# Sync queue: modulation-weight loads moved three pairs behind the main weight loads, with the stream routine rewritten

A Trainium2 kernel in raw Bass, reviewed for correctness before it was run.

## The reference

~~~python
import jax, jax.numpy as jnp
from jax import lax
import numpy as np
import jax
import jax.numpy as jnp
D_MODEL = 2048
BATCH = 1
SEQ = 512
DEPTH = 1
D_MIX = D_MODEL
WIDTH_A = D_MIX // 2
WIDTH_B = D_MIX - WIDTH_A
CHUNK = 128
HEADS_A = 8
DH_A = WIDTH_A // HEADS_A
HEADS_B = 16
DH_B = WIDTH_B // HEADS_B
Q_BLOCK = 128
EPS = 1e-6
SPLIT_SIZES = (WIDTH_A, WIDTH_A, WIDTH_A, WIDTH_B, WIDTH_B, WIDTH_B, WIDTH_B, HEADS_B)
D_IN = sum(SPLIT_SIZES)
def _split_points(sizes):
    pts, acc = [], 0
    for s in sizes[:-1]:
        acc += s
        pts.append(acc)
    return pts
def rms_norm(x, g):
    xf = x.astype(jnp.float32)
    y = xf * lax.rsqrt(jnp.mean(xf * xf, axis=-1, keepdims=True) + EPS)
    return (y * g.astype(jnp.float32)).astype(x.dtype)
def layer_norm(x, g, b):
    xf = x.astype(jnp.float32)
    mu = jnp.mean(xf, axis=-1, keepdims=True)
    xc = xf - mu
    var = jnp.mean(xc * xc, axis=-1, keepdims=True)
    y = xc * lax.rsqrt(var + EPS) * g.astype(jnp.float32) + b.astype(jnp.float32)
    return y.astype(x.dtype)
def chunked_spatial_gating(u, v, ln_g, ln_b, w_s, b_s):
    bsz, s, _ = v.shape
    n = s // CHUNK
    v = layer_norm(v, ln_g, ln_b)
    vc = v.reshape(bsz, n, CHUNK, HEADS_A, DH_A)
    causal = jnp.tril(jnp.ones((CHUNK, CHUNK), dtype=bool))
    w = jnp.where(causal[None], w_s, jnp.zeros_like(w_s))
    mixed = jnp.einsum('hts,bnshd->bnthd', w, vc) + b_s.T[None, None, :, :, None]
    return u * mixed.reshape(bsz, s, WIDTH_A)
def forgetting_attention(q, k, v, f_logit, b_f):
    bsz, s, _ = q.shape
    nb = s // Q_BLOCK
    to_heads = lambda t: t.reshape(bsz, s, HEADS_B, DH_B).transpose(0, 2, 1, 3)
    q, k, v = to_heads(q), to_heads(k), to_heads(v)
    log_f = jax.nn.log_sigmoid(f_logit.astype(jnp.float32) + b_f.astype(jnp.float32))
    F = jnp.cumsum(log_f, axis=1).transpose(0, 2, 1)
    qb = q.reshape(bsz, HEADS_B, nb, Q_BLOCK, DH_B).transpose(2, 0, 1, 3, 4)
    Fb = F.reshape(bsz, HEADS_B, nb, Q_BLOCK).transpose(2, 0, 1, 3)
    k_pos = jnp.arange(s)
    scale = DH_B ** -0.5
    def block(args):
        qi, Fi, i = args
        q_pos = i * Q_BLOCK + jnp.arange(Q_BLOCK)
        logits = jnp.einsum('bhqd,bhkd->bhqk', qi, k).astype(jnp.float32) * scale
        logits = logits + (Fi[..., :, None] - F[..., None, :])
        logits = jnp.where(q_pos[:, None] >= k_pos[None, :], logits, -jnp.inf)
        p = jax.nn.softmax(logits, axis=-1)
        return jnp.einsum('bhqk,bhkd->bhqd', p.astype(v.dtype), v)
    out = lax.map(block, (qb, Fb, jnp.arange(nb)))
    return out.transpose(1, 0, 3, 2, 4).reshape(bsz, s, WIDTH_B)
def first_inputs(seed: int = 0) -> dict:
    key = jax.random.key(seed)
    ks = jax.random.split(key, 16)
    f32 = jnp.float32
    nrm = lambda k, shape: jax.random.normal(k, shape, dtype=f32)
    row_scale = (1.0 / jnp.sqrt(jnp.arange(1, CHUNK + 1, dtype=f32)))[None, None, :, None]
    b_f = jnp.linspace(1.0, 5.0, HEADS_B, dtype=f32)[None, :] + 0.1 * nrm(ks[11], (DEPTH, HEADS_B))
    return {
        "x": nrm(ks[0], (BATCH, SEQ, D_MODEL)),
        "c": nrm(ks[1], (BATCH, D_MODEL)),
        "norm_g": 1.0 + 0.1 * nrm(ks[2], (DEPTH, D_MODEL)),
        "w_ada": nrm(ks[3], (DEPTH, D_MODEL, 3 * D_MODEL)) * D_MODEL ** -0.5,
        "b_ada": 0.01 * nrm(ks[4], (DEPTH, 3 * D_MODEL)),
        "w_in": nrm(ks[5], (DEPTH, D_MODEL, D_IN)) * D_MODEL ** -0.5,
        "ln_v_g": 1.0 + 0.1 * nrm(ks[6], (DEPTH, WIDTH_A)),
        "ln_v_b": 0.01 * nrm(ks[7], (DEPTH, WIDTH_A)),
        "w_s": nrm(ks[8], (DEPTH, HEADS_A, CHUNK, CHUNK)) * row_scale,
        "b_s": 1.0 + 0.1 * nrm(ks[9], (DEPTH, HEADS_A, CHUNK)),
        "b_f": b_f,
        "w_out": nrm(ks[10], (DEPTH, D_MIX, D_MODEL)) * D_MIX ** -0.5,
        "final_g": 1.0 + 0.1 * nrm(ks[12], (D_MODEL,)),
    }
def first_block(x, c, norm_g, w_ada, b_ada, w_in, ln_v_g, ln_v_b, w_s, b_s, b_f, w_out, final_g):
    cond = jax.nn.silu(c)
    pts = _split_points(SPLIT_SIZES)
    for l in range(DEPTH):
        mod = cond @ w_ada[l] + b_ada[l]
        shift, scale, gate = jnp.split(mod, 3, axis=-1)
        h = rms_norm(x, norm_g[l]) * (1.0 + scale[:, None, :]) + shift[:, None, :]
        z = h @ w_in[l]
        u_a, v_a, g_a, q_b, k_b, v_b, g_b, f_b = jnp.split(z, pts, axis=-1)
        y_a = chunked_spatial_gating(jax.nn.gelu(u_a, approximate=False),
                                     jax.nn.gelu(v_a, approximate=False),
                                     ln_v_g[l], ln_v_b[l], w_s[l], b_s[l]) * jax.nn.silu(g_a)
        y_b = forgetting_attention(q_b, k_b, v_b, f_b, b_f[l]) * jax.nn.silu(g_b)
        y = jnp.concatenate([y_a, y_b], axis=-1) @ w_out[l]
        x = x + gate[:, None, :] * y
    return rms_norm(x, final_g)
DEPTH_2 = 2
GRID_W = 64
CTX_LEN = 256
GLA_HEADS = 4
GLA_DK = 256
GLA_DV = 256
GLA_KEY_W = GLA_HEADS * GLA_DK
GLA_VAL_W = GLA_HEADS * GLA_DV
GLA_GATE_RANK = 16
GLA_TAU = 16.0
GLA_CHUNK = 64
CONV_W = D_MODEL // 2
CONV_K = 3
POOL_W = D_MODEL
POOL_WINDOWS = (2, 4, 8, 16)
POOL_GROUP = POOL_W // len(POOL_WINDOWS)
E_SIZES = (GLA_KEY_W, GLA_VAL_W, GLA_GATE_RANK, GLA_GATE_RANK, GLA_KEY_W, GLA_VAL_W,
           CONV_W, CONV_W, CONV_W, CONV_W)
E_IN = sum(E_SIZES)
E_STATE_COLS = GLA_KEY_W + GLA_VAL_W + 2 * GLA_GATE_RANK
E_MIX = GLA_VAL_W + CONV_W
O_IN = 2 * POOL_W
LN_EPS = 1e-5
def layer_norm_2(x, g, b):
    xf = x.astype(jnp.float32)
    mu = jnp.mean(xf, axis=-1, keepdims=True)
    var = jnp.mean(jnp.square(xf - mu), axis=-1, keepdims=True)
    return ((xf - mu) * lax.rsqrt(var + LN_EPS)).astype(x.dtype) * g + b
def rms_norm_2(x, g):
    xf = x.astype(jnp.float32)
    return xf * lax.rsqrt(jnp.mean(jnp.square(xf), axis=-1, keepdims=True) + LN_EPS) * g.astype(jnp.float32)
def modulation(cond, w, b, n):
    m = jax.nn.silu(cond) @ w[:, :n * D_MODEL] + b[:n * D_MODEL]
    return jnp.split(m, n, axis=-1)
def split_cols(h, sizes):
    idx = [int(i) for i in np.cumsum(sizes)[:-1]]
    return jnp.split(h, idx, axis=-1)
def to_heads(t, d):
    bn, L, _ = t.shape
    return t.reshape(bn, L, -1, d).transpose(0, 2, 1, 3)
def from_heads(t):
    bn, H, L, d = t.shape
    return t.transpose(0, 2, 1, 3).reshape(bn, L, H * d)
def flip_seq(t):
    return jnp.flip(t, axis=2)
def gate_log(r, w, b):
    return jax.nn.log_sigmoid((r @ w + b).astype(jnp.float32)) / GLA_TAU
def gla_chunked(q, k, v, log_a, s0):
    bn, H, L, _ = q.shape
    dv = v.shape[-1]
    C = GLA_CHUNK
    nc = L // C
    def to_chunks(t):
        return jnp.moveaxis(t.astype(jnp.float32).reshape(bn, H, nc, C, t.shape[-1]), 2, 0)
    lower = np.tril(np.ones((C, C), dtype=bool))[:, :, None]
    def step(s, inp):
        qc, kc, vc, lac = inp
        g = jnp.cumsum(lac, axis=-2)
        diff = g[..., :, None, :] - g[..., None, :, :]
        decay = jnp.exp(jnp.where(lower, diff, -jnp.inf))
        scores = jnp.einsum('bhik,bhjk,bhijk->bhij', qc, kc, decay)
        o = (jnp.einsum('bhij,bhjv->bhiv', scores, vc)
             + jnp.einsum('bhik,bhkv->bhiv', qc * jnp.exp(g), s))
        g_last = g[..., -1:, :]
        s_new = (jnp.exp(g_last)[..., 0, :, None] * s
                 + jnp.einsum('bhjk,bhjv->bhkv', kc * jnp.exp(g_last - g), vc))
        return s_new, o
    s_fin, o = lax.scan(step, s0, (to_chunks(q), to_chunks(k), to_chunks(v), to_chunks(log_a)))
    o = jnp.moveaxis(o, 0, 2).reshape(bn, H, L, dv)
    return o, s_fin
def gla_final_state(k, v, log_a):
    g = jnp.cumsum(log_a, axis=-2)
    return jnp.einsum('bhtk,bhtv->bhkv', k * jnp.exp(g[..., -1:, :] - g), v)
def context_states(hs, w_gf, b_gf, w_gb, b_gb):
    k, v, rf, rb = split_cols(hs, E_SIZES[:4])
    k = to_heads(k, GLA_DK).astype(jnp.float32)
    v = to_heads(v, GLA_DV).astype(jnp.float32)
    la_f = to_heads(gate_log(rf, w_gf, b_gf), GLA_DK)
    la_b = to_heads(gate_log(rb, w_gb, b_gb), GLA_DK)
    s_f = gla_final_state(k, v, la_f)
    s_b = gla_final_state(flip_seq(k), flip_seq(v), flip_seq(la_b))
    return s_f, s_b
def conv3_centred(x, w):
    zero = jnp.zeros_like(x[..., :1, :])
    x_prev = jnp.concatenate([zero, x[..., :-1, :]], axis=-2)
    x_next = jnp.concatenate([x[..., 1:, :], zero], axis=-2)
    return w[0] * x_prev + w[1] * x + w[2] * x_next
def centred_window_mean(x, window, axis):
    L = x.shape[axis]
    xf = jnp.moveaxis(x, axis, 0).astype(jnp.float32)
    cs = jnp.concatenate([jnp.zeros_like(xf[:1]), jnp.cumsum(xf, axis=0)], axis=0)
    t = np.arange(L)
    lo = np.clip(t - window // 2, 0, L)
    hi = np.clip(t + window - window // 2, 0, L)
    cnt = (hi - lo).astype(np.float32).reshape((L,) + (1,) * (xf.ndim - 1))
    mean = (cs[hi] - cs[lo]) / cnt
    return jnp.moveaxis(mean, 0, axis).astype(x.dtype)
def even_mixer(h, s0_f, s0_b, w_gf, b_gf, w_gb, b_gb, gla_norm_w, conv_w, w_out, grid):
    bn, L, _ = h.shape
    k, v, rf, rb, q, gate_b, a_b, a_c, a_x, gate_a = split_cols(h, E_SIZES)
    qh = to_heads(q * (GLA_DK ** -0.5), GLA_DK)
    kh = to_heads(k, GLA_DK)
    vh = to_heads(v, GLA_DV)
    la_f = to_heads(gate_log(rf, w_gf, b_gf), GLA_DK)
    la_b = to_heads(gate_log(rb, w_gb, b_gb), GLA_DK)
    o_f, s_f = gla_chunked(qh, kh, vh, la_f, s0_f)
    o_b, s_b = gla_chunked(flip_seq(qh), flip_seq(kh), flip_seq(vh), flip_seq(la_b), s0_b)
    o = rms_norm_2(o_f + flip_seq(o_b), gla_norm_w)
    y_b = from_heads(o).astype(h.dtype) * jax.nn.silu(gate_b)
    u = (a_c * a_x).reshape(bn, grid[0], grid[1], CONV_W)
    u = conv3_centred(u, conv_w).reshape(bn, L, CONV_W)
    y_a = a_b * u * jax.nn.silu(gate_a)
    return jnp.concatenate([y_b, y_a], axis=-1) @ w_out, s_f, s_b
def odd_mixer(h, w_pool, pool_scale, w_out, grid):
    bn, L, _ = h.shape
    xp, gate = jnp.split(h, 2, axis=-1)
    xg = xp.reshape(bn, grid[0], grid[1], POOL_W)
    groups = jnp.split(xg, len(POOL_WINDOWS), axis=-1)
    z = jnp.stack([centred_window_mean(g, w, 1) - g for g, w in zip(groups, POOL_WINDOWS)], axis=-2)
    z = jnp.einsum('brcgi,gio->brcgo', z, w_pool).reshape(bn, L, POOL_W) * pool_scale
    return (z * jax.nn.silu(gate)) @ w_out
def second_inputs(seed: int = 0) -> dict:
    key = jax.random.key(seed)
    ks = jax.random.split(key, 20)
    ne = (DEPTH_2 + 1) // 2
    no = DEPTH_2 // 2
    beta = (8.0 * DEPTH_2) ** -0.25
    def nrm(k, shape, s):
        return jax.random.normal(k, shape, jnp.float32) * s
    return {
        'x': nrm(ks[0], (BATCH, SEQ, D_MODEL), 1.0),
        'c': nrm(ks[1], (BATCH, D_MODEL), 1.0),
        'ctx': nrm(ks[2], (BATCH, CTX_LEN, D_MODEL), 1.0),
        'c_ctx': nrm(ks[3], (D_MODEL,), 1.0),
        'w_ada': nrm(ks[4], (DEPTH_2, D_MODEL, 3 * D_MODEL), 0.5 * D_MODEL ** -0.5),
        'b_ada': nrm(ks[5], (DEPTH_2, 3 * D_MODEL), 0.02),
        'ln_g': 1.0 + nrm(ks[6], (DEPTH_2, D_MODEL), 0.02),
        'ln_b': nrm(ks[7], (DEPTH_2, D_MODEL), 0.02),
        'w_in_e': nrm(ks[8], (ne, D_MODEL, E_IN), D_MODEL ** -0.5),
        'w_gate_f': nrm(ks[9], (ne, GLA_GATE_RANK, GLA_KEY_W), GLA_GATE_RANK ** -0.5),
        'b_gate_f': nrm(ks[10], (ne, GLA_KEY_W), 0.1),
        'w_gate_b': nrm(ks[11], (ne, GLA_GATE_RANK, GLA_KEY_W), GLA_GATE_RANK ** -0.5),
        'b_gate_b': nrm(ks[12], (ne, GLA_KEY_W), 0.1),
        'gla_norm_w': 1.0 + nrm(ks[13], (ne, GLA_DV), 0.02),
        'conv_w': nrm(ks[14], (ne, CONV_K, CONV_W), CONV_K ** -0.5),
        'w_out_e': nrm(ks[15], (ne, E_MIX, D_MODEL), beta * E_MIX ** -0.5),
        'w_in_o': nrm(ks[16], (no, D_MODEL, O_IN), D_MODEL ** -0.5),
        'w_pool': nrm(ks[17], (no, len(POOL_WINDOWS), POOL_GROUP, POOL_GROUP), POOL_GROUP ** -0.5),
        'pool_scale': 1.0 + nrm(ks[18], (no, POOL_W), 0.02),
        'w_out_o': nrm(ks[19], (no, POOL_W, D_MODEL), beta * POOL_W ** -0.5),
    }
def second_block(x, c, ctx, c_ctx, w_ada, b_ada, ln_g, ln_b, w_in_e, w_gate_f, b_gate_f,
              w_gate_b, b_gate_b, gla_norm_w, conv_w, w_out_e, w_in_o, w_pool, pool_scale, w_out_o):
    alpha = (2.0 * DEPTH_2) ** 0.25
    bn, L, _ = x.shape
    rows = L // GRID_W
    lc = ctx.shape[1]
    c_lat = c[:, None, :]
    c_c = c_ctx[None, None, :]
    s_zero = jnp.zeros((bn, GLA_HEADS, GLA_DK, GLA_DV), jnp.float32)
    ctx_s = ctx
    for i in range(DEPTH_2):
        j = i // 2
        ctx_needed = any(l % 2 == 0 for l in range(i + 1, DEPTH_2))
        sh, sc, gt = modulation(c_lat, w_ada[i], b_ada[i], 3)
        u = x * (1.0 + sc) + sh
        if i % 2 == 0:
            if ctx_needed:
                sh_c, sc_c, gt_c = modulation(c_c, w_ada[i], b_ada[i], 3)
                uc = ctx_s * (1.0 + sc_c) + sh_c
                yc, s_f, s_b = even_mixer(uc @ w_in_e[j], s_zero, s_zero, w_gate_f[j], b_gate_f[j],
                                          w_gate_b[j], b_gate_b[j], gla_norm_w[j], conv_w[j],
                                          w_out_e[j], (1, lc))
                ctx_s = layer_norm_2(alpha * ctx_s + gt_c * yc, ln_g[i], ln_b[i])
            else:
                sh_c, sc_c = modulation(c_c, w_ada[i], b_ada[i], 2)
                uc = ctx_s * (1.0 + sc_c) + sh_c
                s_f, s_b = context_states(uc @ w_in_e[j][:, :E_STATE_COLS], w_gate_f[j], b_gate_f[j],
                                          w_gate_b[j], b_gate_b[j])
            y, _, _ = even_mixer(u @ w_in_e[j], s_f, s_b, w_gate_f[j], b_gate_f[j], w_gate_b[j],
                                 b_gate_b[j], gla_norm_w[j], conv_w[j], w_out_e[j], (rows, GRID_W))
        else:
            if ctx_needed:
                sh_c, sc_c, gt_c = modulation(c_c, w_ada[i], b_ada[i], 3)
                uc = ctx_s * (1.0 + sc_c) + sh_c
                yc = odd_mixer(uc @ w_in_o[j], w_pool[j], pool_scale[j], w_out_o[j], (lc, 1))
                ctx_s = layer_norm_2(alpha * ctx_s + gt_c * yc, ln_g[i], ln_b[i])
            y = odd_mixer(u @ w_in_o[j], w_pool[j], pool_scale[j], w_out_o[j], (rows, GRID_W))
        x = layer_norm_2(alpha * x + gt * y, ln_g[i], ln_b[i])
    return x
def setup_inputs(seed=0):
    out = dict(first_inputs(seed))
    for name, value in second_inputs(seed + 1).items():
        if name != "x":
            out[name + "_2"] = value
    return out
def reference(
    x, c, norm_g, w_ada, b_ada, w_in, ln_v_g, ln_v_b, w_s, b_s, b_f, w_out, final_g, c_2, ctx_2,
    c_ctx_2, w_ada_2, b_ada_2, ln_g_2, ln_b_2, w_in_e_2, w_gate_f_2, b_gate_f_2, w_gate_b_2,
    b_gate_b_2, gla_norm_w_2, conv_w_2, w_out_e_2, w_in_o_2, w_pool_2, pool_scale_2, w_out_o_2,
):
    x = first_block(
        x, c, norm_g, w_ada, b_ada, w_in, ln_v_g, ln_v_b, w_s, b_s, b_f, w_out, final_g,
    )
    return second_block(
        x, c_2, ctx_2, c_ctx_2, w_ada_2, b_ada_2, ln_g_2, ln_b_2, w_in_e_2, w_gate_f_2,
        b_gate_f_2, w_gate_b_2, b_gate_b_2, gla_norm_w_2, conv_w_2, w_out_e_2, w_in_o_2,
        w_pool_2, pool_scale_2, w_out_o_2,
    )
_drawn_inputs = setup_inputs
def setup_inputs(seed=0):
    import zlib
    import numpy as np
    out = dict(_drawn_inputs(seed))
    spreads = {}
    factors = {'b_ada': 4.917,
     'ln_v_b': 8.0,
     'ctx_2': 8.0,
     'c_ctx_2': 8.0,
     'b_ada_2': 6.424,
     'w_gate_f_2': 8.0,
     'b_gate_f_2': 8.0,
     'w_gate_b_2': 8.0,
     'b_gate_b_2': 8.0,
     'gla_norm_w_2': 47.913,
     'pool_scale_2': 46.305}
    for name, (base, spread) in spreads.items():
        noise = np.random.default_rng([zlib.crc32(name.encode()), seed]).standard_normal(out[name].shape)
        drawn = base * np.exp(spread * noise) if base else spread * noise
        out[name] = jnp.asarray(drawn.astype(out[name].dtype))
    for name, factor in factors.items():
        out[name] = (out[name] * factor).astype(out[name].dtype)
    return out
~~~

## The kernel before

This version passed the check below.

Parts that the change does not touch are left out, as marked.

~~~python
import numpy as np
import concourse.bass as bass
from concourse import mybir
P = 128
D = 2048
S = 512
SC = 256
KT = D // P
GC = 512
NT = S // P
NTC = SC // P
EPS, LN_EPS = 1e-6, 1e-5
ALPHA = float(np.float32(4.0 ** 0.25))
TAU = 16.0
HEADS_A, HEADS_B, DH_B = 8, 16, 64
GLA_HEADS, DK = 4, 256
GRID_R, GRID_W = 8, 64
LEVELS = (64, 32, 16, 8, 4, 2, 1)
RING = 4
RAW = 4
NEG = -1.0e30
B1, E_IN = "w_in", "w_in_e_2"
def plan():
    g = []
    def add(name, w, col, n, mode, operand, kt=KT, tile0=0, tok=S, width=GC):
        for i in range(n):
            g.append(dict(name=name, i=i, n=n, w=w, col=col + GC * i, width=width, mode=mode,
                          operand=operand, kt=kt, tile0=tile0 + 4 * i if kt < KT else 0, tok=tok, part=None))
    add("va", B1, 1024, 2, "N", 0)
    add("f", B1, 7072, 1, "T", 0, width=112)
    add("q", B1, 3072, 2, "T", 0)
    add("k", B1, 4096, 2, "T", 0)
# ... lines 33 to 36 left out
    add("wo1", "w_out", 0, 4, "T", 1)
    add("cr", E_IN, 2048, 1, "T", 2, tok=SC, width=P)
    add("ck", E_IN, 0, 2, "N", 2, tok=SC)
    add("cv", E_IN, 1024, 2, "N", 2, tok=SC)
    add("r", E_IN, 2048, 1, "T", 3, width=P)
    add("ek", E_IN, 0, 2, "T", 3)
    add("eq", E_IN, 2080, 2, "T", 3)
# ... lines 44 to 52 left out
    for i in range(4):
        g.append(dict(name="pool", i=i, n=4, w=f"w_pool_2.{i}", col=0, width=GC, mode="T", operand=6,
                      kt=4, tile0=4 * i, tok=S, part=None))
    add("wo3", "w_out_o_2", 0, 4, "T", 7)
    first = {}
    kc = 0
    for n, x in enumerate(g):
        x["kc"] = kc
        kc += x["kt"]
        first.setdefault(x["name"], n)
    total = kc
    n0, n1 = first["va"], first["r"]
    for j in range(16):
        g[n0 + j]["part"] = 8 + j
    for j in range(12):
        g[n1 + j]["part"] = 24 + j
    return g, first, total
GROUPS, FIRST, CHUNKS = plan()
DVE_EVAC = ("wo1", "wo2", "wo3", "eax", "eab", "xp", "pool")
N_START = 8
VEC = {}
# ... lines 74 to 78 left out
NVEC = _at
def evacuations(upto, engine):
    return sum((x["name"] in DVE_EVAC) == (engine == "dve") for x in GROUPS[:upto])
N_CONST = 7 * P + S
TMP = 0
AT_X_TOK, AT_START, AT_WS_RAW = 0, 8192, 16384
AT_VA, AT_K, AT_V, AT_WST, AT_BS, AT_F, AT_FQ = 2048, 6144, 10240, 14336, 15360, 16384, 16896
AT_NEGF, AT_LOGIT, AT_PT, AT_OTOK, AT_KST, AT_QST = 2048, 3072, 4096, 5120, 5632, 0
AT_XRES, AT_SQ, AT_RSTD = 2048, 4096, 8192
AT_CTOK, AT_KC, AT_VC, AT_RC, AT_WGC = 8704, 8704, 10752, 12800, 13056
AT_LAC, AT_TC, AT_STO = 0, 4096, 13056
AT_RT, AT_WG, AT_VE, AT_ST, AT_VH, AT_G, AT_E, AT_M, AT_AM, AT_R, AT_QB = (
    2048, 2560, 3072, 7168, 8192, 9216, 10240, 11264, 13312, 15360, 15872)
AT_CONV = 3072
AT_ROWS, AT_GATE = 2048, 4352
AT_OUT = 8704
ARENA = 17408
class Build:
    def __init__(self, nc, A, out):
        self.nc, self.A, self.out = nc, A, out
        f32, f32r, u8 = mybir.dt.float32, mybir.dt.float32r, mybir.dt.uint8
        def sb(name, shape, dt=f32):
            return nc.alloc_sbuf_tensor(name, shape, dt)
        self.op_hi = sb("op_hi", [P, KT, S], f32r)
        self.op_lo = sb("op_lo", [P, KT, S], f32r)
        self.Y = sb("Y", [P, KT, S])
        self.w_raw = sb("w_raw", [P, RAW, 2, GC])
        self.w_hi = sb("w_hi", [P, RING, GC], f32r)
        self.w_lo = sb("w_lo", [P, RING, GC], f32r)
        self.a_raw = sb("a_raw", [P, 2, 2, GC])
        self.acc = sb("acc", [P, 2, 2, GC])
        self.const = sb("const", [P, N_CONST])
        self.masks = sb("masks", [P, 2 * len(LEVELS), P], u8)
# ... lines 112 to 116 left out
        self.ps = nc.alloc_psum_tensor("ps", [P, 8, GC], f32)
# ... lines 118 to 123 left out
        self.x_sp = nc.dram_tensor("x_spill", (P, KT, S), f32, kind="Internal").ap()
        self.f_sp = nc.dram_tensor("f_spill", (HEADS_B, S), f32, kind="Internal").ap()
        self.s_sp = nc.dram_tensor("state_spill", (P, GLA_HEADS, 4 * DK), f32, kind="Internal").ap()
        self.sems = {}
        self.bank_free = [self.sem("even_banks_free"), self.sem("odd_banks_free")]
        self.w_in = [self.sem(f"weights_in_{i}") for i in range(RAW)]
        self.a_in = [self.sem(f"modulation_in_{i}") for i in range(2)]
        self.start_in = [self.sem(f"start_in_{i}") for i in range(8)]
    def at(self, word, *shape):
# ... lines 133 to 139 left out
        if len(shape) == 3:
            v = v.rearrange("p (a b c) -> p a b c", a=shape[0], b=shape[1])
        return v
    def sem(self, name):
        if name not in self.sems:
            self.sems[name] = self.nc.alloc_semaphore(name)
        return self.sems[name]
    def weight(self, g):
        name, _, part = g["w"].partition(".")
        w = self.A[name]
        w = w[0, int(part)] if part else w[0]
        return w.rearrange("(k p) n -> p k n", p=P)
def ordinal(n):
    return sum(x["part"] is not None for x in GROUPS[:n])
def ctx_part(part):
    return 12 <= part < 20
TMP_USERS = ("ua", "ga", "gb", "egb", "ega")
def tmp_uses(n):
    return sum(x["name"] in TMP_USERS for x in GROUPS[:n])
def sync_program(B, sp):
    A, sem, at = B.A, B.sem, B.at
    rows = B.Y[:, 15, :].rearrange("p (r c) -> p r c", c=P)
    loads = 0
    def vector(name, src):
        nonlocal loads
        k, n = VEC[name], src.shape[0]
        while n:
            r, q = divmod(k, P)
            m = min(n, P - q)
            sp.dma_start(rows[q:q + m, r, :], src[0:m, :]).then_inc(sem("rows_in"), 16)
            loads += 1
            k, n = k + m, n - m
            src = src[m:, :] if n else src
    cut = lambda a: a.rearrange("(k p) -> k p", p=P)
    vector("c", cut(A["c"][0]))
    vector("c2", cut(A["c_2"][0]))
    vector("cc", cut(A["c_ctx_2"]))
    vector("norm_g", cut(A["norm_g"][0]))
    vector("final_g", cut(A["final_g"]))
    vector("b_ada", cut(A["b_ada"][0]))
    VEC["b_ada_2"] = VEC["b_ada"] + 48
    vector("b_ada_2", A["b_ada_2"].rearrange("l (k p) -> (l k) p", p=P))
    vector("ln_g", A["ln_g_2"].rearrange("l (k p) -> (l k) p", p=P))
    vector("ln_b", A["ln_b_2"].rearrange("l (k p) -> (l k) p", p=P))
    vector("gla_w", cut(A["gla_norm_w_2"][0]))
    vector("conv", A["conv_w_2"][0].rearrange("t (k p) -> (t k) p", p=P))
    vector("pool_s", cut(A["pool_scale_2"][0]))
    assert loads == N_ROW_LOADS, loads
    sp.dma_start(B.const[:, :], A["const"]).then_inc(sem("const_in"), 16)
    ring = at(AT_START, 8, 1024)
    w_ada = A["w_ada"][0].rearrange("(k p) n -> p k n", p=P)
    for n in range(64):
        pair, kt = divmod(n, KT)
        if n >= 8:
            sp.wait_ge(sem("acc_step"), start_step(n - 8))
        sp.dma_start(ring[:, n % 8, :], w_ada[:, kt, pair * 1024:(pair + 1) * 1024]).then_inc(B.start_in[n % 8], 16)
        if n == 7:
            sp.dma_start(at(AT_X_TOK, NT, D), A["x"][0].rearrange("(n p) d -> p n d", p=P)).then_inc(sem("x_in"), 16)
            sp.dma_start(at(AT_WS_RAW, HEADS_A, P), A["w_s"][0].rearrange("h t s -> t h s")).then_inc(sem("ws_in"), 16)
            sp.dma_start(B.bf[96:112, :], A["b_f"].rearrange("o h -> h o")).then_inc(sem("bf_in"), 16)
            sp.dma_start(B.a_raw[:, :, :, :].rearrange("p a b c -> p (a b c)")[:, 0:2 * len(LEVELS) * P],
                         A["masks"]).then_inc(sem("masks_in"), 16)
    sp.wait_ge(sem("x_turned"), KT)
    sp.dma_start(B.x_sp, B.Y[:, :, :]).then_inc(sem("spilled"), 16)
    def spill_stream(m):
        sp.wait_ge(sem("scaled"), 4 * (m + 1))
        sp.dma_start(B.x_sp, B.Y[:, :, :]).then_inc(sem("spilled"), 16)
    def stream(n, middle=None):
        g = GROUPS[n]
        w = B.weight(g)
        c = g["col"]
        part = g["part"]
        if part is not None:
            src = A["w_ada"][0] if part < 12 else A["w_ada_2"][(part - 12) // 12]
            src = src.rearrange("(k p) n -> p k n", p=P)
            o = ordinal(n)
            ac = (part % 12) * GC
        def pairs(r, some):
            for s in some:
                if g["kc"] + 2 * s >= 8:
                    sp.wait_ge(sem("lo_done"), r * 8 + (g["kc"] - 8 + 2 * s + 2))
                slot = (g["kc"] // 2 + s) % RAW
                kt = r * 8 + 2 * s
                sp.dma_start(B.w_raw[:, slot, :, 0:g["width"]],
                             w[:, ds(kt, 2), c:c + g["width"]]).then_inc(B.w_in[slot], 16)
                if part is not None:
                    if o or s >= 2:
                        sp.wait_ge(sem("part_tile"), r * 8 + (KT * o + 2 * s - 2))
                    sp.dma_start(B.a_raw[:, s % 2, :, :], src[:, ds(kt, 2), ac:ac + GC]).then_inc(B.a_in[s % 2], 16)
        def ds(a, k):
            return bass.ds(a, k) if not isinstance(a, int) else slice(a, a + k)
        if middle:
            pairs(0, range(2))
            middle()
            pairs(0, range(2, 4))
            pairs(1, range(4))
        elif g["kt"] == KT and n > 0:
            with sp.Fori(0, 2) as r:
                pairs(r, range(4))
        elif n == 0:
            pairs(0, range(4))
            for s in range(4):
                sp.wait_ge(sem("lo_done"), 2 * s + 2)
                sp.dma_start(B.w_raw[:, s, :, :], w[:, 8 + 2 * s:10 + 2 * s, c:c + GC]).then_inc(B.w_in[s], 16)
                sp.wait_ge(sem("part_tile"), 6 + 2 * s)
                sp.dma_start(B.a_raw[:, s % 2, :, :], src[:, 8 + 2 * s:10 + 2 * s, ac:ac + GC]).then_inc(B.a_in[s % 2], 16)
        else:
            pairs(0, range(g["kt"] // 2))
    def residual(n):
        i = GROUPS[n]["i"]
        if i == 0:
            sp.wait_ge(sem("spilled"), 16 * (1 + ("wo1", "wo2", "wo3").index(GROUPS[n]["name"])))
            sp.wait_ge(B.bank_free[(n - 1) % 2], (n - 1) // 2 + 1)
        else:
            sp.wait_ge(B.bank_free[(n - 1) % 2], (n - 1) // 2 + 1)
        sp.dma_start(at(AT_XRES, 4, S), B.x_sp[:, 4 * i:4 * i + 4, :]).then_inc(sem("residual_in"), 16)
    def attention_loads():
        sp.wait_ge(sem("mixed"), HEADS_A)
        for h in range(2):
            sp.dma_start(at(AT_NEGF, 2, S)[:, h, :], B.f_sp[h:h + 1, :].to_broadcast([P, S])).then_inc(B.sem(f"f_row_in_{h}"), 16)
        with sp.Fori(1, HEADS_B // 2) as i:
            for h in range(2):
                sp.wait_ge(sem("logits"), i * 8 + (4 * h - 4))
                sp.dma_start(at(AT_NEGF, 2, S)[:, h, :],
                             B.f_sp[bass.ds(i * 2 + h, 1), :].to_broadcast([P, S])).then_inc(B.sem(f"f_row_in_{h}"), 16)
    def state_stores():
        spill_stream(1)
        sp.wait_ge(sem("states_out"), 1)
        sp.dma_start(B.s_sp.rearrange("p h w -> p (h w)"), at(AT_STO, 1, 4096)[:, 0, :]).then_inc(sem("states_spilled"), 16)
    def head_loads():
        sp.wait_ge(sem("states_spilled"), 16)
        sp.wait_ge(sem("gates_cleared"), 2)
        def head(i):
            gate_weights(B, sp, at(AT_WG, 2, DK), bass.ds(i * DK, DK) if not isinstance(i, int) else slice(0, DK),
                         sem("head_in"))
            sp.dma_start(at(AT_ST, 1, 4 * DK)[:, 0, :],
                         B.s_sp[:, bass.ds(i, 1), :].rearrange("p o w -> p (o w)") if not isinstance(i, int)
                         else B.s_sp[:, i, :]).then_inc(sem("head_in"), 16)
        head(0)
        with sp.Fori(1, GLA_HEADS) as i:
            sp.wait_ge(sem("o_mm"), i)
            head(i)
    middles = {FIRST["ua"]: attention_loads, FIRST["r"]: state_stores, FIRST["egb"]: head_loads,
               FIRST["xp"]: lambda: spill_stream(2)}
    sp.wait_ge(sem("masks_made"), 1)
    sp.wait_ge(sem("acc_step"), start_step(63))
    sp.dma_start(at(AT_BS, 1, HEADS_A * P)[:, 0, :],
                 A["b_s"].rearrange("o h t -> o (h t)").to_broadcast([P, HEADS_A * P])).then_inc(sem("bs_in"), 16)
    names = [x["name"] for x in GROUPS]
    for n, name in enumerate(names):
        g = GROUPS[n]
        if name == "va" and g["i"] == 1:
            sp.wait_ge(sem("op_tile"), KT)
            for r, v in enumerate(("ln_v_g", "ln_v_b")):
                sp.dma_start(at(TMP, 2, 1024)[:, r, :], A[v].to_broadcast([P, 1024])).then_inc(sem("ln_rows_in"), 16)
        stream(n, middles.get(n))
        if name == "q" and g["i"] == 0:
            sp.wait_ge(sem("f_summed"), 1)
            sp.dma_start(B.f_sp, B.arena[96:112, AT_F:AT_F + S]).then_inc(sem("f_spilled"), 16)
            sp.wait_ge(sem("f_spilled"), 16)
            for b in range(NT):
                sp.dma_start(at(AT_FQ, NT, HEADS_B)[:, b, :],
                             B.f_sp[:, b * P:(b + 1) * P].rearrange("h p -> p h")).then_inc(sem("f_cols_in"), 16)
        if name in ("wo1", "wo2", "wo3"):
            residual(n)
        if name == "wo1" and g["i"] == 3:
            sp.dma_start(at(AT_CTOK, NTC, D), A["ctx_2"][0].rearrange("(n p) d -> p n d", p=P)).then_inc(sem("ctx_in"), 16)
        if name == "cr":
            sp.wait_ge(sem("gates_cleared"), 1)
            gate_weights(B, sp, at(AT_WGC, 2, 1024), slice(0, 1024), sem("ctx_gates_in"))
    for t in range(NT):
        sp.wait_ge(sem("out_rows"), t + 1)
        sp.dma_start(B.out[0, t * P:(t + 1) * P, :], at(AT_OUT, 2, D)[:, t % 2, :]).then_inc(sem(f"out_done_{t % 2}"), 16)
    for k in range(2):
        sp.wait_ge(sem(f"out_done_{k}"), 16 * NT // 2)
def gate_weights(B, sp, dst, cols, signal):
    for d, (w, b) in enumerate((("w_gate_f_2", "b_gate_f_2"), ("w_gate_b_2", "b_gate_b_2"))):
        sp.dma_start(dst[16 * d:16 * d + 16, d, :], B.A[w][0][:, cols]).then_inc(signal, 16)
        sp.dma_start(dst[32:33, d, :], B.A[b][0:1, cols]).then_inc(signal, 16)
N_ROW_LOADS = 12
def start_step(n):
    pair, kt = divmod(n, KT)
    return 34 * pair + 2 + 2 * (kt + 1)
def pool_program(B, pool):
    nc, sem, at = B.nc, B.sem, B.at
    n = FIRST["wo1"]
    pool.wait_ge(B.bank_free[n % 2], n // 2 + 1)
    nc.gpsimd.memset(at(AT_WGC, 1, 2048)[0:33, 0, :], 0.0)
    nc.gpsimd.drain()
    nc.gpsimd.memset(B.arena[32:33, AT_RC:AT_RC + SC], 1.0)
    nc.gpsimd.drain()
    nc.gpsimd.memset(B.small[0:1, 95:96], 0.0).then_inc(sem("gates_cleared"), 1)
    pool.wait_ge(sem("states_out"), 1)
    nc.gpsimd.memset(at(AT_WG, 1, 512)[0:33, 0, :], 0.0)
    nc.gpsimd.drain()
    nc.gpsimd.memset(B.arena[32:33, AT_RT:AT_RT + S], 1.0)
    nc.gpsimd.drain()
    nc.gpsimd.memset(B.small[0:1, 95:96], 0.0).then_inc(sem("gates_cleared"), 1)
def scalar_program(B, act):
    nc, sem, at, ps, Y = B.nc, B.sem, B.at, B.ps, B.Y
    ACT = mybir.ActivationFunctionType
    f32 = mybir.dt.float32
    Act = nc.scalar.activation
    def high_tile(c, width):
        raw, fill = c // 2 % RAW, c // (2 * RAW)
        if c % 2 == 0:
            act.wait_ge(B.w_in[raw], 16 * (fill + 1))
        if c >= RING:
            act.wait_ge(sem("w_used"), c - RING + 1)
        Act(B.w_hi[:, c % RING, 0:width], B.w_raw[:, raw, c % 2, 0:width], ACT.Copy).then_inc(sem("hi_done"), 1)
    def ahead(n):
        c, k, width = GROUPS[n]["kc"], GROUPS[n]["kt"], GROUPS[n]["width"]
        after = GROUPS[n + 1]["width"] if n + 1 < len(GROUPS) else 0
        if k == KT and after == width:
            with act.Fori(0, 2) as r:
                for t in range(c + 4, c + 12):
                    raw = t // 2 % RAW
                    if t % 2 == 0:
                        act.wait_ge(B.w_in[raw], r * 16 + 16 * (t // (2 * RAW) + 1))
                    act.wait_ge(sem("w_used"), r * 8 + (t - RING + 1))
                    Act(B.w_hi[:, t % RING, 0:width], B.w_raw[:, raw, t % 2, 0:width],
                        ACT.Copy).then_inc(sem("hi_done"), 1)
        else:
            for t in range(c + 4, c + k):
                high_tile(t, width)
            if after:
                for t in range(c + k, c + k + 4):
                    high_tile(t, after)
    def split_hi(operand, src, tok=S, tiles=KT, ready=None):
        if operand:
            last = max(x["kc"] + x["kt"] for x in GROUPS if x["operand"] == operand - 1)
            act.wait_ge(sem("w_used"), last)
        for t in range(tiles):
            Act(B.op_hi[:, t, 0:tok], src(t), ACT.Copy).then_inc(sem("op_high"), 1)
    def from_mod(operand, tok=S):
        def src(t):
            act.wait_ge(sem("modulated"), modulated(operand) + t + 1)
            return at(TMP, 4, S)[:, t % 4, 0:tok]
        split_hi(operand, src, tok)
    def from_y(operand, first=0, tiles=KT):
        def src(t):
            return Y[:, t, :]
        split_hi(operand, src)
    def norm(m):
        sqr = at(AT_SQ, 2, 2048)
        for j in range(4):
            if m >= 2:
                act.wait_ge(sem("centred"), 4 * (m - 2) + j + 1)
            elif m == 1:
                n = FIRST["wo1"] + j
                act.wait_ge(B.bank_free[n % 2], n // 2 + 1)
# ... lines 391 to 419 left out
    for s in range(4):
        high_tile(s, GC)
    for n, g in enumerate(GROUPS):
        name, i = g["name"], g["i"]
        ahead(n)
        bank = 4 * (n % 2)
        free = B.bank_free[n % 2]
        if name not in DVE_EVAC:
            act.wait_ge(sem("w_used"), g["kc"] + g["kt"])
        banks = ps[:, bank:bank + 4, :]
        if name == "va":
            Act(at(AT_VA, NT, 1024)[:, :, i * GC:(i + 1) * GC], banks, ACT.Gelu).then_inc(free, 1)
            if i == 1:
                act.wait_ge(sem("value_variance"), 1)
# ... lines 434 to 449 left out
        if name == "v":
            Act(at(AT_V, NT, 1024)[:, :, i * GC:(i + 1) * GC], banks, ACT.Copy).then_inc(free, 1)
            if i == 1:
                nc.scalar.drain()
# ... lines 454 to 469 left out
        if name == "ck":
            Act(at(AT_KC, NTC, 1024)[:, :, i * GC:(i + 1) * GC], ps[:, bank:bank + 2, :], ACT.Copy).then_inc(free, 1)
        if name == "cv":
            Act(at(AT_VC, NTC, 1024)[:, :, i * GC:(i + 1) * GC], ps[:, bank:bank + 2, :], ACT.Copy).then_inc(free, 1)
            if i == 1:
                context_scalar(B, act)
# ... lines 476 to 483 left out
        if name == "ev":
            Act(at(AT_VE, NT, 1024)[:, :, i * GC:(i + 1) * GC], banks, ACT.Copy).then_inc(free, 1)
            if i == 1:
                nc.scalar.drain()
# ... lines 488 to 505 left out
    for t in range(NT):
        for j in range(4):
            k = 4 * t + j
            act.wait_ge(sem("out_turned"), k + 1)
            if t >= 2 and j == 0:
                act.wait_ge(sem(f"out_done_{t % 2}"), 16 * (t // 2))
            Act(at(AT_OUT, 2, D)[:, t % 2, j * GC:(j + 1) * GC], ps[:, k % 4, :], ACT.Copy).then_inc(sem("out_taken"), 1)
        nc.scalar.drain().then_inc(sem("out_rows"), 1)
MOD_OPERANDS = {0: 0, 2: 16, 3: 32, 5: 48}
def modulated(operand):
    return MOD_OPERANDS[operand]
def attention_scalar(B, act):
    nc, sem, at, ps, Y = B.nc, B.sem, B.at, B.ps, B.Y
    ACT = mybir.ActivationFunctionType
# ... lines 520 to 523 left out
    with act.Fori(0, HEADS_B // 2) as i:
        act.wait_ge(sem("scores"), i * 8 + 1)
        act.sem_inc(sem("scalar_passed"), 1)
        Act(at(AT_QST, 1, S), Y[:, bass.ds(i + 8, 1), :], ACT.Copy).then_inc(sem("staged"), 1)
        Act(at(AT_KST, 1, S), at(AT_K, 8, S)[:, bass.ds(i, 1), :], ACT.Copy).then_inc(sem("staged"), 1)
        for u in range(9):
            if u < 8:
# ... lines 531 to 540 left out
        act.sem_inc(sem("scalar_passed"), 1)
        Act(Y[:, bass.ds(i + 8, 1), :], ps[:, 6:7, :], ACT.Copy).then_inc(sem("o_taken"), 1)
def context_scalar(B, act):
    nc, sem, at, ps = B.nc, B.sem, B.at, B.ps
    ACT = mybir.ActivationFunctionType
    Act = nc.scalar.activation
    tc = at(AT_TC, 8, GC)
    act.wait_ge(sem("ctx_logits"), 1)
    Act(tc, ps[:, :, :], ACT.Abs)
# ... lines 550 to 556 left out
    act.wait_ge(sem("ctx_states"), 1)
    Act(at(AT_STO, 8, GC), ps[:, :, :], ACT.Copy).then_inc(sem("states_out"), 1)
def gla_scalar(B, act):
    nc, sem, at, ps, Y = B.nc, B.sem, B.at, B.ps, B.Y
    ACT = mybir.ActivationFunctionType
# ... lines 562 to 565 left out
    with act.Fori(0, GLA_HEADS) as i:
        act.wait_ge(sem("heads_done"), i + 1)
        act.sem_inc(sem("scalar_passed"), 1)
        Act(at(AT_VH, NT, DK), at(AT_VE, NT, 1024)[:, :, bass.ds(i * DK, DK)], ACT.Copy)
        Act(M[:, 0, :, :], Y[:, bass.ds(i * 2, 2), :], ACT.Copy)
        Act(M[:, 1, :, :], Y[:, bass.ds(i * 2 + 8, 2), :], ACT.Copy).then_inc(sem("head_staged"), 1)
        act.wait_ge(sem("g_logits"), i + 1)
        Act(tmp, ps[:, 0:4, :], ACT.Abs)
# ... lines 574 to 601 left out
def tensor_program(B, pe):
    nc, sem, at, ps, Y = B.nc, B.sem, B.at, B.ps, B.Y
    f32 = mybir.dt.float32
    mm = nc.tensor.matmul
    def turn(out, src, rows=P):
        return nc.tensor.transpose(out, src, B.ident[0:rows, 0:rows])
    def reduce_parts(parity, out):
        for v in range(2):
            for j in range(4):
                last = mm(out[:, 4 * v + j:4 * v + j + 1], B.acc[:, parity, v, j * P:(j + 1) * P], B.ones[:, 0:1],
                          start=True, stop=True)
        return last
    def tile_products(g, n, slot, t, taken=None):
        bank = 4 * (n % 2)
        k = g["tile0"] + t
        first, last_t = t == 0, t == g["kt"] - 1
        hi, lo = B.w_hi[:, slot, :], B.w_lo[:, slot, :]
        if g["mode"] == "T":
            w, tok = g["width"], g["tok"]
            for j in range((w + P - 1) // P):
                m = min(P, w - j * P)
                if j == 3 and taken is not None:
                    pe.wait_ge(sem("part_taken"), taken)
                dst = ps[0:m, bank + j, 0:tok]
                cols = slice(j * P, j * P + m)
                mm(dst, hi[:, cols], B.op_hi[:, k, 0:tok], start=first, stop=False)
                mm(dst, hi[:, cols], B.op_lo[:, k, 0:tok], start=False, stop=False)
                last = mm(dst, lo[:, cols], B.op_hi[:, k, 0:tok], start=False, stop=last_t)
        else:
            for j in range(g["tok"] // P):
                if j == 3 and taken is not None:
                    pe.wait_ge(sem("part_taken"), taken)
                dst = ps[:, bank + j, :]
                rows = slice(j * P, j * P + P)
                mm(dst, B.op_hi[:, k, rows], hi, start=first, stop=False)
                mm(dst, B.op_lo[:, k, rows], hi, start=False, stop=False)
                last = mm(dst, B.op_hi[:, k, rows], lo, start=False, stop=last_t)
        return last
    def group(n, r=None):
        g = GROUPS[n]
        c = lambda v, per: v if r is None else r * per + v
        if n >= 2:
            pe.wait_ge(B.bank_free[n % 2], c(n // 2, 1))
        pending = n >= 2 and GROUPS[n - 2]["part"] is not None
        taken = c(ordinal(n - 1), 2) if pending else None
        hook = n >= 1 and GROUPS[n - 1]["part"] is not None
        for t in range(g["kt"]):
            pe.wait_ge(sem("lo_done"), c(g["kc"] + t + 1, 32))
            pe.wait_ge(sem("op_tile"), KT * g["operand"] + g["tile0"] + t + 1)
            tile_products(g, n, (g["kc"] + t) % RING, t, taken if t == 0 else None).then_inc(sem("w_used"), 1)
            if hook and t == 5:
                o = ordinal(n)
                pe.wait_ge(sem("part_tile"), c(KT * o, 2 * KT))
                pe.wait_ge(B.bank_free[(n - 1) % 2], c((n - 1) // 2 + 1, 1))
                reduce_parts((o - 1) % 2, ps[:, 4 * ((n + 1) % 2) + 3, :]).then_inc(sem("part_summed"), 1)
# ... lines 657 to 691 left out
    for p in range(4):
        pe.wait_ge(sem("acc_step"), 34 * (p + 1))
        reduce_parts(p % 2, ps[:, 0, 8 * p:8 * p + 8]).then_inc(sem("start_summed"), 1)
    def run(first, pairs):
        beside = lambda n: [GROUPS[k]["part"] is not None for k in (n - 2, n - 1, n)]
        assert all(beside(first + 2 * k) == beside(first) for k in range(pairs))
        if pairs == 1:
            group(first)
            group(first + 1)
        else:
            with pe.Fori(0, pairs) as r:
                group(first, r)
                group(first + 1, r)
    F = FIRST
# ... lines 706 to 755 left out
def mixer_tensor(B, pe):
    nc, sem, at, ps, Y = B.nc, B.sem, B.at, B.ps, B.Y
    mm = nc.tensor.matmul
    for n in (FIRST["v"], FIRST["v"] + 1):
        pe.wait_ge(B.bank_free[n % 2], n // 2 + 1)
    pe.wait_ge(sem("part_taken"), ordinal(FIRST["v"] + 1))
    pe.wait_ge(sem("value_normed"), 1)
    pe.wait_ge(sem("ws_masked"), 1)
# ... lines 764 to 775 left out
    with pe.Fori(0, HEADS_B // 2) as i:
        pe.wait_ge(sem("staged"), i * 2 + 2)
        for s in range(10):
            if s < 8:
                half, b = s // 4, s % 4
                rows = slice(DH_B * half, DH_B * (half + 1))
                pe.wait_ge(sem("score_slots"), i * 8 + s + 1)
                last = mm(ps[:, s % 2, 0:P * (b + 1)], q[rows, b * P:(b + 1) * P], k[rows, 0:P * (b + 1)],
# ... lines 784 to 793 left out
            if s >= 2:
# ... lines 795 to 797 left out
                for c in range(u % 4 + 1):
                    last = mm(ps[:, 4 + u % 2, 0:DH_B], p_t[:, u % 2, c * P:(c + 1) * P],
                              v[:, c, bass.ds(i * P + DH_B * (u // 4), DH_B)], start=c == 0, stop=c == u % 4)
                last.then_inc(sem("pv"), 1)
        pe.wait_ge(sem("o_scaled"), i * 8 + 10)
# ... lines 803 to 807 left out
def context_tensor(B, pe):
# ... lines 809 to 815 left out
    for d in range(2):
        for t in range(NTC):
            for c in range(2):
                last = mm(ps[:, 4 * d + 2 * t + c, :], r_c[0:33, t * P:(t + 1) * P], wg[0:33, d, c * GC:(c + 1) * GC],
                          start=True, stop=True)
    last.then_inc(sem("ctx_logits"), 1)
    pe.wait_ge(sem("ctx_gates"), 1)
    la = at(AT_LAC, 8, GC)
    for d in range(2):
        for t in range(NTC):
            for c in range(2):
                bank = 4 * d + 2 * t + c
                tri = (B.tri_gt, B.tri_lt)[d]
                other = t == d
                mm(ps[:, bank, :], tri, la[:, bank, :], start=True, stop=not other)
                last = mm(ps[:, bank, :], B.ones, la[:, 4 * d + 2 * (1 - t) + c, :], start=False, stop=True) if other else last
    nc.tensor.drain().then_inc(sem("ctx_sums"), 1)
# ... lines 833 to 842 left out
def gla_tensor(B, pe):
# ... lines 844 to 849 left out
    for n in (FIRST["ev"], FIRST["ev"] + 1):
        pe.wait_ge(B.bank_free[n % 2], n // 2 + 1)
    pe.wait_ge(sem("part_taken"), ordinal(FIRST["ev"] + 1))
    with pe.Fori(0, GLA_HEADS) as i:
        pe.wait_ge(sem("head_in"), i * 80 + 80)
# ... lines 855 to 895 left out
        for a in range(2):
            cols = slice(a * P, (a + 1) * P)
            for j in range(NT):
                mm(ps[:, 4 + a, :], vh[:, j, cols], am[:, j, :], start=j == 0, stop=False)
# ... lines 900 to 909 left out
def vector_program(B, dve):
    nc, sem, at, ps, Y = B.nc, B.sem, B.at, B.ps, B.Y
    ALU, AX = mybir.AluOpType, mybir.AxisListType
    f32 = mybir.dt.float32
    V = nc.vector
    def low_tile(c, width):
        dve.wait_ge(sem("hi_done"), c + 1)
        if c >= RING:
            dve.wait_ge(sem("w_used"), c - RING + 1)
        V.tensor_tensor(B.w_lo[:, c % RING, 0:width], B.w_raw[:, c // 2 % RAW, c % 2, 0:width],
                        B.w_hi[:, c % RING, 0:width].bitcast(f32), ALU.subtract).then_inc(sem("lo_done"), 1)
    def part_tile(n, t, r=0):
        part, o = GROUPS[n]["part"], ordinal(n)
        vectors = [(VEC["c"] if part < 12 else VEC["c2"])] + ([VEC["cc"]] if ctx_part(part) else [])
        dve.wait_ge(B.a_in[t // 2 % 2], r * 32 + 16 * (4 * o + t // 4 + 1))
        if o or t or not isinstance(r, int):
            dve.wait_ge(sem("part_tile"), r * 8 + KT * o + t)
        for v, first in enumerate(vectors):
            col = B.vec[:, first + t:first + t + 1] if isinstance(r, int) else B.vec[:, bass.ds(r * 8 + (first + t), 1)]
            sums = B.acc[:, o % 2, v, :]
            last = V.scalar_tensor_tensor(out=sums, in0=B.a_raw[:, t // 2 % 2, t % 2, :], scalar=col, in1=sums,
                                          op0=ALU.mult, op1=ALU.add)
        last.then_inc(sem("part_tile"), 1)
    def ahead(n):
        g = GROUPS[n]
        c, k, width, part = g["kc"], g["kt"], g["width"], g["part"]
        after = GROUPS[n + 1]["width"] if n + 1 < len(GROUPS) else 0
        if part is not None:
            V.memset(B.acc[:, ordinal(n) % 2, :, :], 0.0)
            V.drain()
        if k == KT and after == width and n > 0:
            with dve.Fori(0, 2) as r:
                for t in range(8):
                    x = c + 4 + t
                    dve.wait_ge(sem("hi_done"), r * 8 + (x + 1))
                    dve.wait_ge(sem("w_used"), r * 8 + (x - RING + 1))
                    V.tensor_tensor(B.w_lo[:, x % RING, 0:width], B.w_raw[:, x // 2 % RAW, x % 2, 0:width],
                                    B.w_hi[:, x % RING, 0:width].bitcast(f32), ALU.subtract).then_inc(sem("lo_done"), 1)
                    if part is not None:
                        part_tile(n, t, r)
# ... lines 950 to 959 left out
    def take_part(part, bank, count):
# ... lines 961 to 964 left out
        V.drain().then_inc(sem("part_taken"), 1)
    def put_part(part, sums, col):
        bias = B.vec[:, VEC["b_ada"] + 4 * part:VEC["b_ada"] + 4 * part + 4]
        V.tensor_tensor(B.mod[:, col:col + 4], sums, bias, ALU.add)
        if part % 12 // 4 == 1:
            V.drain()
            V.tensor_scalar(B.mod[:, col:col + 4], B.mod[:, col:col + 4], 1.0, None, ALU.add)
    def split_lo(t, src, tok=S, signal=True):
        V.tensor_tensor(B.op_lo[:, t, 0:tok], src, B.op_hi[:, t, 0:tok].bitcast(f32), ALU.subtract)\
            .then_inc(sem("op_tile"), 1)
    def last_use(operand):
        return max(x["kc"] + x["kt"] for x in GROUPS if x["operand"] == operand)
    def modulate(operand, shift, scale, src, tok=S, ready=None):
        if operand:
            dve.wait_ge(sem("w_used"), last_use(operand - 1))
# ... lines 980 to 1060 left out
    for n, g in enumerate(GROUPS):
# ... lines 1062 to 1066 left out
        if name in DVE_EVAC:
            dve.wait_ge(sem("w_used"), g["kc"] + g["kt"])
            V.drain()
        if name == "va" and i == 1:
# ... lines 1071 to 1081 left out
            mv = B.small[:, 64:72].rearrange("p (a b) -> p a b", b=2)
            V.tensor_scalar(B.small[:, 0:4], mv[:, :, 1], EPS, None, ALU.add).then_inc(sem("value_variance"), 1)
            dve.wait_ge(sem("value_deviation"), 1)
            V.reciprocal(B.small[:, 4:8], B.small[:, 0:4])
# ... lines 1086 to 1096 left out
        if name == "f":
# ... lines 1098 to 1103 left out
            V.drain()
            V.tensor_scalar(f, B.arena[96:112, AT_FQ:AT_FQ + S], -1.0, None, ALU.mult).then_inc(sem("f_summed"), 1)
        if name == "v" and i == 1:
            dve.wait_ge(sem("bs_in"), 16)
# ... lines 1108 to 1192 left out
def attention_vector(B, dve):
    nc, sem, at, ps = B.nc, B.sem, B.at, B.ps
    ALU, AX = mybir.AluOpType, mybir.AxisListType
    V = nc.vector
# ... lines 1197 to 1200 left out
    with dve.Fori(0, HEADS_B // 2) as i:
        for u in range(10):
            if u < 8:
# ... lines 1204 to 1209 left out
                L = logit[:, u % 2, 0:w]
# ... lines 1211 to 1219 left out
            if u >= 2:
# ... lines 1221 to 1227 left out
                V.tensor_scalar(o_tok[:, k % 4, DH_B * (k // 4):DH_B * (k // 4 + 1)], ps[:, 4 + k % 2, 0:DH_B],
                                B.small[:, 24 + k:25 + k], None, ALU.mult).then_inc(sem("o_scaled"), 1)
def context_vector(B, dve):
    nc, sem, at, ps = B.nc, B.sem, B.at, B.ps
    ALU = mybir.AluOpType
    V = nc.vector
# ... lines 1234 to 1246 left out
def gla_vector(B, dve):
    nc, sem, at, ps, Y = B.nc, B.sem, B.at, B.ps, B.Y
    ALU = mybir.AluOpType
    V = nc.vector
# ... lines 1251 to 1258 left out
    with dve.Fori(0, GLA_HEADS) as i:
# ... lines 1260 to 1334 left out
        R = at(AT_R, S)
# ... lines 1336 to 1344 left out
def pool_vector(B, dve, i, banks, free):
    nc, sem, at, Y = B.nc, B.sem, B.at, B.Y
    ALU = mybir.AluOpType
    V = nc.vector
# ... lines 1349 to 1371 left out
def model_kernel(nc, A, out):
    B = Build(nc, A, out)
# ... lines 1374 to 1403 left out
_INS = ["x", "c", "norm_g", "w_ada", "b_ada", "w_in", "ln_v_g", "ln_v_b", "w_s", "b_s", "b_f", "w_out", "final_g",
# ... lines 1405 to 1407 left out
def kernel(**inputs):
# ... lines 1409 to 1414 left out
    for name, a in arrays.items():
        feeds[f"in_{name}"] = a
        A[name] = nc.dram_tensor(f"in_{name}", a.shape, mybir.dt.from_np(a.dtype), kind="ExternalInput").ap()
    out = nc.dram_tensor("out_0", (1, S, D), mybir.dt.float32, kind="ExternalOutput").ap()
# ... lines 1419 to 1421 left out
~~~

## The change

The sync engine streams two things in one queue: the pairs of main weight tiles, and for 28 of the groups the pairs of modulation tiles that the vector engine folds in beside them. The vector engine works four weight tiles ahead of its part tiles, so a modulation pair is needed later than the weight pair of the same number. The rewrite issues each modulation pair `LAG = 3` weight pairs later, so that waiting for a free `a_raw` slot no longer holds back weights that are needed sooner. The last three pairs of a group are issued inside the next group's stream, and a group with a `middle` step flushes them before that step.

~~~diff
--- before.py
+++ after.py
@@ -203,49 +203,44 @@
     sp.dma_start(B.x_sp, B.Y[:, :, :]).then_inc(sem("spilled"), 16)
     def spill_stream(m):
         sp.wait_ge(sem("scaled"), 4 * (m + 1))
         sp.dma_start(B.x_sp, B.Y[:, :, :]).then_inc(sem("spilled"), 16)
+    def weights(n, m, r=0):
+        g = GROUPS[n]
+        slot = (g["kc"] // 2 + m) % RAW
+        if g["kc"] + 2 * m >= 2 * RAW:
+            sp.wait_ge(sem("lo_done"), r * 8 + (g["kc"] + 2 * m - 2 * RAW + 2))
+        tiles = slice(2 * m, 2 * m + 2) if isinstance(r, int) else bass.ds(r * 8 + 2 * m, 2)
+        sp.dma_start(B.w_raw[:, slot, :, 0:g["width"]],
+                     B.weight(g)[:, tiles, g["col"]:g["col"] + g["width"]]).then_inc(B.w_in[slot], 16)
+    def modulation(n, m):
+        part, o = GROUPS[n]["part"], ordinal(n)
+        if part is None:
+            return
+        src = A["w_ada"][0] if part < 12 else A["w_ada_2"][(part - 12) // 12]
+        src = src.rearrange("(k p) n -> p k n", p=P)
+        c = part % 12 * GC
+        if o or m >= 2:
+            sp.wait_ge(sem("part_tile"), KT * o + 2 * m - 2)
+        sp.dma_start(B.a_raw[:, m % 2, :, :], src[:, 2 * m:2 * m + 2, c:c + GC]).then_inc(B.a_in[m % 2], 16)
     def stream(n, middle=None):
-        g = GROUPS[n]
-        w = B.weight(g)
-        c = g["col"]
-        part = g["part"]
-        if part is not None:
-            src = A["w_ada"][0] if part < 12 else A["w_ada_2"][(part - 12) // 12]
-            src = src.rearrange("(k p) n -> p k n", p=P)
-            o = ordinal(n)
-            ac = (part % 12) * GC
-        def pairs(r, some):
-            for s in some:
-                if g["kc"] + 2 * s >= 8:
-                    sp.wait_ge(sem("lo_done"), r * 8 + (g["kc"] - 8 + 2 * s + 2))
-                slot = (g["kc"] // 2 + s) % RAW
-                kt = r * 8 + 2 * s
-                sp.dma_start(B.w_raw[:, slot, :, 0:g["width"]],
-                             w[:, ds(kt, 2), c:c + g["width"]]).then_inc(B.w_in[slot], 16)
-                if part is not None:
-                    if o or s >= 2:
-                        sp.wait_ge(sem("part_tile"), r * 8 + (KT * o + 2 * s - 2))
-                    sp.dma_start(B.a_raw[:, s % 2, :, :], src[:, ds(kt, 2), ac:ac + GC]).then_inc(B.a_in[s % 2], 16)
-        def ds(a, k):
-            return bass.ds(a, k) if not isinstance(a, int) else slice(a, a + k)
-        if middle:
-            pairs(0, range(2))
-            middle()
-            pairs(0, range(2, 4))
-            pairs(1, range(4))
-        elif g["kt"] == KT and n > 0:
+        pairs = GROUPS[n]["kt"] // 2
+        before = n and GROUPS[n - 1]["part"] is not None
+        if GROUPS[n]["part"] is None and not before and not middle and pairs == 8:
             with sp.Fori(0, 2) as r:
-                pairs(r, range(4))
-        elif n == 0:
-            pairs(0, range(4))
-            for s in range(4):
-                sp.wait_ge(sem("lo_done"), 2 * s + 2)
-                sp.dma_start(B.w_raw[:, s, :, :], w[:, 8 + 2 * s:10 + 2 * s, c:c + GC]).then_inc(B.w_in[s], 16)
-                sp.wait_ge(sem("part_tile"), 6 + 2 * s)
-                sp.dma_start(B.a_raw[:, s % 2, :, :], src[:, 8 + 2 * s:10 + 2 * s, ac:ac + GC]).then_inc(B.a_in[s % 2], 16)
-        else:
-            pairs(0, range(g["kt"] // 2))
+                for m in range(4):
+                    weights(n, m, r)
+            return
+        for m in range(pairs):
+            weights(n, m)
+            if m < LAG and before and not (middle and m == 2):
+                modulation(n - 1, 8 - LAG + m)
+            if middle and m == 1:
+                if before:
+                    modulation(n - 1, 7)
+                middle()
+            if m >= LAG:
+                modulation(n, m - LAG)
     def residual(n):
         i = GROUPS[n]["i"]
         if i == 0:
             sp.wait_ge(sem("spilled"), 16 * (1 + ("wo1", "wo2", "wo3").index(GROUPS[n]["name"])))
@@ -316,8 +311,9 @@
     for d, (w, b) in enumerate((("w_gate_f_2", "b_gate_f_2"), ("w_gate_b_2", "b_gate_b_2"))):
         sp.dma_start(dst[16 * d:16 * d + 16, d, :], B.A[w][0][:, cols]).then_inc(signal, 16)
         sp.dma_start(dst[32:33, d, :], B.A[b][0:1, cols]).then_inc(signal, 16)
 N_ROW_LOADS = 12
+LAG = 3
 def start_step(n):
     pair, kt = divmod(n, KT)
     return 34 * pair + 2 + 2 * (kt + 1)
 def pool_program(B, pool):
~~~

## The check

The check is the build for the chip, then a run in the instruction-level simulator with its race detector on. The run must end, and the outputs must be finite and agree with the reference within bounds. The ways it can end:

A. it passes
B. a data race: two accesses to the same memory (SBUF, PSUM or DRAM) that nothing orders, a PSUM bank conflict among them
C. a semaphore race: a wait that different increments can meet, or an increment or clear that is not ordered with a wait and can change what the wait sees
D. deadlock or hang: instructions wait on each other for ever, whether the build finds the cycle, the simulator stops, or the run times out
E. NaN or inf turns up in an output or on the way
F. wrong values: finite, but they differ from the reference by more than the check allows
G. a read of memory that was never written or still holds another tile's data, or an access out of bounds
H. the build refuses the kernel: no space, an operand or instruction that the hardware rules do not allow, or a check of the builder such as low-precision accumulation
I. the chip stops the program with an error

## The review, before the run

Only the order and unrolling of the sync queue change. The compute engines keep their order, so the risks are a cycle through the in-order queue, a lost or misnumbered load, or an ordering that the old position gave for free.

**Count and order of modulation loads.** `m >= LAG` issues pairs 0..4 of group n, and the next stream issues 5, 6, 7 through `modulation(n - 1, 8 - LAG + m)`. With a `middle`, pair 7 goes out at m = 1 and `not (middle and m == 2)` suppresses the duplicate. The order stays 0..7 per group, four loads per `a_in` slot, which matches `16 * (4 * o + t // 4 + 1)`. Part groups are 0–15 and 24–35. Groups 16 and 36 have no part, but `before` keeps them off the `Fori` path, so the tails of 15 and 35 are loaded. Every group that carries a tail has eight pairs; the two-pair `pool` groups follow no part group.

**`a_raw` reuse.** Pair m waits for `part_tile >= KT * o + 2 * m - 2`, so pair m-2 in the same slot has been consumed. For group 24, o = 16 and pair 0 waits for 254 of the 256 earlier increments. Only one load per `a_in` semaphore is in flight. The masks staged in `a_raw` are covered by `masks_made`.

**`w_raw` reuse.** The wait is `kc + 2m - 6`, plus `r * 8` in the loop, the same as before. It covers both tiles of the pair four earlier. Eight tiles per trip keep the slot number constant over r.

**Deadlock inside a group.** DVE does low tile c+4+t, then part t. Part 2m needs modulation m, which is queued behind weights m+3, and those wait for `lo_done >= c + 2m`. DVE has already reached c+2m+5 by then. The slot wait of modulation m-3 needs part 2m-9, that is low tile c+2m-5, whose weights are already queued.

**Group boundary.** Modulation 7 follows weights (n,2), which need `lo_done >= kc_n - 2`. DVE reaches part 14 only after low tile kc_n+2, so there is no cycle. The PE hook at t == 5 needs all parts of n-1, and DVE finishes those before it makes low tile kc_n+4.

**Middles.** Attention (stream 9) and the GLA heads (stream 31) run after DVE completes `ahead(8)` and `ahead(30)`, which need modulation 7. That pair is issued before `middle()`. Pairs 0 and 1 of the new group now follow the middle, but DVE cannot reach its part 0 earlier anyway: low tile c+4 needs weights pair 2, which was after the middle in both versions. Streams 24 and `xp` carry no tail.

**Waits between streams, with pairs 5–7 still unissued.**
- After stream 3, `f_summed` comes from DVE's group 2 work, which precedes `ahead(3)`.
- `residual(15)` waits for group 14's banks, which ACT frees. That needs parts of group 14 at most, and their loads are in stream 15.
- `residual(16)` needs DVE's evacuation of group 15, and modulation (15,7) is in stream 16 before it.
- Before stream 1, `sp.wait_ge(sem("op_tile"), KT)` now stands ahead of modulations (0,5..7). It is safe if operand 0 is fully split before `ahead(0)`. That code is not shown, but `modulate` is a separate whole-operand routine, and PE cannot release weight slots without operand tiles. This place deserves the least trust.

**Lost implicit ordering.** The row loads into `TMP` are ordered by `op_tile`, `AT_NEGF` by `mixed`, and the head loads by `states_spilled`, `gates_cleared` and `o_mm`. None relies on the `part_tile` waits that moved.

**Build and numerics.** Slices, columns and dtypes are the old ones. `LAG` is a module global defined before any call. More unrolled sync instructions cost nothing in correctness. Arithmetic is untouched.

Chances: A 0.91, B 0.02, C 0.01, D 0.04, E 0.003, F 0.007, G 0.003, H 0.005, I 0.002.

Forecast: A

## The result

The version passed the check.

## Which parts matter

Each of these was run through the same check:

- the change without its part at lines 207 to 247 (from `def stream(n, middle=None):`) of the kernel before: passed the check

## Why

The change alters one in-order queue, so it can hold only if each moved load still comes before anything in that queue that waits, directly or not, on its consumer.

**The lag inside a group.** On sync, `weights(n, m + 3)` stands ahead of `modulation(n, m)`. Its wait, `g["kc"] + 2 * m - 2 * RAW + 2` with m+3 put in, asks for `lo_done >= c + 2m`. DVE makes low tile c+4+2m before part 2m (shown for the looped branch of DVE's `ahead`; the other branch, which group 0 takes, is left out), so `lo_done` can reach c+2m+5 before DVE needs that modulation pair. Keeping the lag below six pairs matters. At six, the weights ahead would ask for c+2m+6, while DVE stood at c+2m+5 waiting on `a_in`. That would be a cycle (not run).

**The group boundary.** `modulation(n - 1, 8 - LAG + m)` supplies pairs 5, 6 and 7, so four loads still reach each `a_in` semaphore per group. The part wait `16 * (4 * o + t // 4 + 1)` keeps its meaning. Pair 7 follows weights pair 2, which needs `lo_done >= kc_n - 2`. DVE has already passed that when it reaches part 14.

**The middles.** In code order, sync's `modulation(n - 1, 7)` comes before `middle()`. `attention_loads` waits for `mixed`, and `head_loads` waits for `o_mm` in its loop. By the review's group count, both depend on DVE work that follows the previous group's parts. If pair 7 stayed at m = 2, sync would wait in the middle for work behind DVE's part 14, and DVE would wait for pair 7 further down the queue (not run). The guard `not (middle and m == 2)` stops a second load of pair 7. That 2 is tied to `LAG = 3`: a lag of four would lose pair 6 and load pair 7 twice at a middle (not run).

**Reuse of slots.** `KT * o + 2 * m - 2` parts done means the previous pair in the same `a_raw` slot has been consumed. For group 24, pair 0 waits for 254, which is the end of group 15's pair 6 in that slot. For `w_raw`, `kc + 2m - 6` low tiles cover both tiles of the pair four earlier. ACT's read is covered too, because `low_tile` waits for `hi_done` first.

**The loop path.** The `Fori` is used only when neither this group nor the one before carries a part. Groups 16 and 36 therefore take the unrolled path and issue the tails of 15 and 35.

**The wait before stream 1.** `sp.wait_ge(sem("op_tile"), KT)` now precedes pairs 5–7 of group 0. Pair 5 serves part 10, which follows low tile 14 if DVE's branch for group 0, left out, keeps the lead of four tiles that the change describes. That tile needs `w_used >= 11`, and PE reaches 11 only with `op_tile >= 11`. The last five operand tiles depend on DVE lines left out, and the pass shows that the wait is met.

**What the runs settle.** The full version passed. The run without the part at lines 207 to 247 also passed. With that part left out, `stream` does not use the new order, so the run tests nothing of the new order. No run isolates the flush, the duplicate guard or the boundary tail. Whether the new order is faster is not shown either.

## On a chip

The pass leaves speed open, and with it whether the lag shortens any stall on a chip; nothing shown measures it. The Trainium skill's page "DMA: Bandwidth & Descriptors" warns that two DMAs in flight on one semaphore can satisfy a wait before the earlier one has landed; by the code, the `part_tile` and `lo_done` waits leave one load in flight per `a_in` and `w_in` semaphore. No chip run is shown.

## The review in hindsight

The forecast was right. The deciding step compared the wait ahead of each moved load with the consumer's progress: "those wait for `lo_done >= c + 2m`. DVE has already reached c+2m+5 by then." Together with "That pair is issued before `middle()`", it closed the two likeliest cycles, the first with numbers and the second by the order of the queue.

The place it trusted least, the `op_tile` wait before stream 1, was left as "safe if operand 0 is fully split before `ahead(0)`". The shown lines carry it further. If DVE keeps its lead of four tiles in group 0, part 10 follows low tile 14, which needs `w_used >= 11`, and PE's `op_tile` wait makes that at least 11 operand tiles. That lead in group 0 and the last five tiles rest on lines left out, so that gap is no fault of the review.

It did not say that the literal `m == 2` holds only for a lag of three. That is harmless here.

## What to carry to other kernels

When loads are moved later in an in-order queue, list every wait that now stands ahead of each one and compare its count with what the consumer has already signalled when it needs the load. Do this also at group boundaries, at steps inserted in mid-stream and at waits between streams, and recount the loads per semaphore. Check that each reused slot whose wait counts one load at a time still has at most one load in flight on its semaphore, since the Trainium skill warns that two in flight can satisfy a wait too early.
